# A change to a kernel

A Trainium2 kernel in raw Bass. Each change is traced through the code before it is run; then its result is given, and at the end why.

## The inputs

From the reference program:

~~~python
D_MODEL = 1024
BATCH = 1
SEQ = 256
DEPTH = 2
CHUNK = 64
GLA_HEADS = 4
GLA_DK = 64
GLA_DV = 128
GLA_RANK = 16
GLA_TAU = 16.0
RET_HEADS = 4
RET_DK = 128
RET_DV = 128
ROPE_BASE = 10000.0
D_FF = 2816
N_EXPERTS = 8
TOP_K = 2
D_FF_EXPERT = 1408
EPS = 1e-6
GLA_QK = GLA_HEADS * GLA_DK
GLA_V = GLA_HEADS * GLA_DV
RET_QK = RET_HEADS * RET_DK
RET_V = RET_HEADS * RET_DV
MIX_WIDTH = GLA_V + RET_V
IN_SPLITS = (GLA_QK, GLA_QK, GLA_V, GLA_V, GLA_RANK, RET_QK, RET_QK, RET_V, RET_V)
IN_WIDTH = sum(IN_SPLITS)
N_DENSE = (DEPTH + 1) // 2
N_MOE = DEPTH // 2
F32 = jnp.float32
GRID_W = 64
CTX_LEN = 256
N_MIXERS = 2
N_A = (DEPTH + 1) // 2
N_B = DEPTH // 2
N_MOD = 9
CONV_DIM = D_MODEL
CONV_W = 3
MLA_HEADS = 8
QK_NOPE = 128
QK_ROPE = 64
QK_HEAD = QK_NOPE + QK_ROPE
V_HEAD = 128
Q_LORA = 256
KV_LORA = 128
QK_SCALE = QK_HEAD ** -0.5
Q_BLOCK = 128
_drawn_inputs = setup_inputs
def setup_inputs(seed=0):
    out = dict(first_inputs(seed))
    for name, value in second_inputs(seed + 1).items():
        if name != "x":
            out[name + "_2"] = value
    return out
def setup_inputs(seed=0):
    import zlib
    import numpy as np
    out = dict(_drawn_inputs(seed))
    spreads = {}
    factors = {'norm_mix_g': 3.217,
     'norm_ffn_g': 2.972,
     'gla_b_alpha': 4.737,
     'gla_norm_g': 8.0,
     'ret_gn_g': 4.397,
     'ret_gn_b': 4.259,
     'ctx_2': 4.111,
     'mla_g_qa_2': 8.0,
     'mla_g_kva_2': 6.75,
     'mla_g_q_2': 8.0,
     'mla_g_k_2': 8.0}
    for name, (base, spread) in spreads.items():
        noise = np.random.default_rng([zlib.crc32(name.encode()), seed]).standard_normal(out[name].shape)
        drawn = base * np.exp(spread * noise) if base else spread * noise
        out[name] = __import__('jax').numpy.asarray(drawn.astype(out[name].dtype))
    for name, factor in factors.items():
        out[name] = (out[name] * factor).astype(out[name].dtype)
    return out
~~~

## The kernel

This version passes the check below. Parts that the changes do not touch are left out, as marked.

~~~python
from contextlib import ExitStack
import numpy as np
import concourse.bass as bass
from concourse import mybir
F32 = mybir.dt.float32
F32R = mybir.dt.float32r
I32 = mybir.dt.int32
U32 = mybir.dt.uint32
ALU = mybir.AluOpType
ACT = mybir.ActivationFunctionType
PE = mybir.EngineType.PE
AX = mybir.AxisListType
PART = 128
D = 1024
KD = D // PART
SEQ = 256
# ... lines 17 to 21 left out
N_EXPERTS = 8
# ... lines 23 to 27 left out
RANK = 16
# ... lines 29 to 41 left out
USED0 = 1
AHEAD = 3
EXPERT_PANELS = (2 * UNITS * KD + UNITS * KD) // PANEL
# ... lines 45 to 53 stand in the diff
    ("win0", 28, 0), ("wout0", 8, 4), ("dense", 2 * EXPERT_PANELS, 2 * EXPERT_GROUPS),
    ("win1", 28, 0), ("wout1", 8, 4), ("moe", N_EXPERTS * MOE_PANELS, 0),
    ("ffn00", 2 * EXPERT_PANELS, 2 * EXPERT_GROUPS), ("conv_cu", 16, 8), ("conv_b", 8, 4), ("conv_out", 8, 4),
# ... lines 57 to 71 left out
    return (KD if q in NARROW else PANEL) * PART
SET0 = {"wout0": 1, "dense": 2, "wout1": 3, "ffn00": 4, "conv_out": 5, "ffn01": 6, "ffn10": 7, "mla_o": 8}
# ... lines 74 to 78 left out
NORM_OF = ("win0", "dense", "win1", "moe", "ffn00", "ffn00", "conv_cu", "ffn01", "ffn10", "mla", "ffn11")
# ... lines 80 to 82 left out
for _name, _n in [("mix_g", 16), ("ffn_g", 16), ("ada_b", 96), ("mod_b", 144),
# ... lines 84 to 141 left out
ROOT_D = float(D) ** -0.5
TWO_PI = 2.0 * np.pi
PI_HI = float(np.float32(6.28125))
PI_MID = float(np.float32(TWO_PI - PI_HI))
PI_LO = float(np.float32(TWO_PI - PI_HI - PI_MID))
ROUND = float(1.5 * 2 ** 23)
PI_MAX = float(np.nextafter(np.float32(np.pi), np.float32(0)))
def build(nc, wstream, adastream, c_rows, c_column, vecs, consts, xT, ctxT, pos, w_ga, w_alpha, router, out, last="end"):
    ctx = ExitStack()
    with ctx:
# ... lines 152 to 157 left out
        mod1 = sb("mod1", [PART, 2, 48])
        with ExitStack() as s:
            wga = sb("wga", [PART, 2, KD, RANK], F32, s)
        mod2 = sb("mod2", [PART, 2, 72, 2])
        amp1 = sb("amp1", [PART, 2, 2, KD])
        with ExitStack() as s:
            wroute_lo = sb("wroute_lo", [PART, KD, N_EXPERTS], F32R, s)
        amp2 = sb("amp2", [PART, 2, 3, KD, 2])
        with ExitStack() as s:
            wroute = sb("wroute", [PART, KD, N_EXPERTS], F32, s)
# ... lines 168 to 217 left out
        with ExitStack() as s:
# ... lines 219 to 243 left out
            with ExitStack() as s2:
# ... lines 245 to 248 left out
                wga_hi = sb("wga_hi", [PART, 2, KD, RANK], F32R, s2)
                wga_lo = sb("wga_lo", [PART, 2, KD, RANK], F32R, s2)
                wroute_hi = sb("wroute_hi", [PART, KD, N_EXPERTS], F32R, s2)
# ... lines 252 to 258 left out
        with ExitStack() as s:
            ada_first = sb("ada_first", [PART, ADA_FIRST, D], F32, s)
        PS = ctx.enter_context(nc.psum_tensor("PS", [PART, 8, 512], F32))
# ... lines 262 to 266 left out
        def V(name, i, n=1):
            return vec[:, VEC[name][0] + i:VEC[name][0] + i + n]
        def C(name):
            return (con if name in EVERYWHERE else con1)[:, CONST[name][0]:CONST[name][0] + CONST[name][1]]
        ident, ones = C("ident"), C("ones")
        cond_column = root[:, 24:24 + KD]
        SHIFT_BANK = 5
        def carve(big, at, sizes):
            views = {}
            for name, shape in sizes:
                n = int(np.prod(shape))
                v = big[:, at:at + n]
# ... lines 279 to 304 left out
        posi, angle, turns, red = (angles_in[:, i, :] for i in range(4))
# ... lines 306 to 321 left out
        x_in, ctx_in, small_in, late_in = sem("x_in"), sem("ctx_in"), sem("small_in"), sem("late_in")
# ... lines 323 to 326 left out
        ada_first_in = [sem(f"ada_first_in{i}") for i in range(ADA_FIRST // ADA_PAIR)]
        ada_done = sem("ada_done")
# ... lines 329 to 340 left out
        def S(name):
            if name not in named:
                named[name] = sem(name)
            return named[name]
# ... lines 345 to 363 left out
        def norm1(layer, which):
            return (SEQ, lambda c, s: amp1[:, layer, which, c:c + 1],
                    lambda c, s: mod1[:, layer, 24 * which + c:24 * which + c + 1])
# ... lines 367 to 377 left out
        FOLDED = (2, 10)
        LAST_SPLIT = {1: "dense", 2: "win1", 3: "moe", 10: "ffn11"}
# ... lines 380 to 386 stand in the diff
        def runs(name):
            return last == "end" or ORDER.index(name) < ORDER.index(last)
        n_panels = P0[last] + AHEAD
        n_ada1 = (ADA1 - ADA_FIRST + 30 * runs("dense") + 18 * runs("win1")) // ADA_SLOTS
        n_ada2 = (MOE_ADA * runs("moe") + sum(FFN[n][1] * FFN[n][3][1] for n in ("ffn00", "ffn01", "ffn10") if runs(n))) // ADA_SLOTS
# ... lines 392 to 412 left out
        def _(sp):
# ... lines 414 to 416 left out
            sp.dma_start(wga[:, :, :, :], w_ga).then_inc(small_in, 16)
            def first_panel(q):
                sp.dma_start(raw[:, q, 0:width(q)], wstream[q, :, 0:width(q)]).then_inc(raw_in[q], 16)
            def first_pair(j):
                pair = adastream[ADA_PAIR * j:ADA_PAIR * j + ADA_PAIR].rearrange("a p n -> p a n")
                sp.dma_start(ada_first[:, ADA_PAIR * j:ADA_PAIR * j + ADA_PAIR, :], pair).then_inc(ada_first_in[j], 16)
            sp.wait_ge(ada_first_in[0], 16)
            first_panel(0)
            first_panel(1)
            sp.wait_ge(ada_first_in[2], 16)
            for j in range(4, 8):
                first_pair(j)
            for q in (2, 3):
                first_panel(q)
# ... lines 431 to 441 stand in the diff
                    sp.dma_start(raw[:, q % RAW_SLOTS, 0:width(q)], wstream[q, :, 0:width(q)]).then_inc(raw_in[q % RAW_SLOTS], 16)
            stream(RAW_SLOTS, 2 * SLOT)
# ... lines 444 to 463 left out
        def _(pool):
            pool.wait_ge(ada_first_in[8], 16)
            for j in range(ADA_SLOTS):
                pool.dma_start(ada[:, j, :], adastream[ADA_FIRST + j]).then_inc(ada_in[j], 16)
            with nc.gpsimd.Fori(1, n_ada1) as r:
                for j in range(ADA_SLOTS):
                    pool.wait_ge(ada_done, ADA_SLOTS * r + (ADA_FIRST - ADA_SLOTS + j + 1))
                    src = adastream[bass.ds(ADA_SLOTS * r + (ADA_FIRST + j), 1)].rearrange("a p n -> p (a n)")
                    pool.dma_start(ada[:, j, :], src).then_inc(ada_in[j], 16)
            if n_ada2:
                for j in range(ADA_SLOTS):
                    pool.wait_ge(ada_done, 2 * ADA1 - ADA_SLOTS + j + 1)
                    pool.dma_start(ada[:, j, :], adastream[2 * ADA1 + j]).then_inc(ada_in[j], 16)
                pool.dma_start(cond[:, :, :], c_rows[:, 1:3, :]).then_inc(cond2_in, 16)
                with nc.gpsimd.Fori(1, n_ada2) as r:
                    for j in range(ADA_SLOTS):
                        pool.wait_ge(ada_done, 2 * ADA_SLOTS * r + (2 * ADA1 - 2 * ADA_SLOTS + 2 * j + 2))
                        src = adastream[bass.ds(ADA_SLOTS * r + (2 * ADA1 + j), 1)].rearrange("a p n -> p (a n)")
                        pool.dma_start(ada[:, j, :], src).then_inc(ada_in[j], 16)
        @block.scalar
        def _(act):
            step = [0]
            def link(ins):
                step[0] += 1
                ins.then_inc(act_step, 1)
                act.wait_ge(act_step, step[0])
# ... lines 490 to 606 left out
                def splits(r, g):
                    while nxt[0] < moe_ahead(r, g):
                        split_hi(p0 + nxt[0])
                        nxt[0] += 1
# ... lines 611 to 708 left out
            for j in range(4):
                pair = adastream[ADA_PAIR * j:ADA_PAIR * j + ADA_PAIR].rearrange("a p n -> p a n")
                act.dma_start(ada_first[:, ADA_PAIR * j:ADA_PAIR * j + ADA_PAIR, :], pair).then_inc(ada_first_in[j], 16)
# ... lines 712 to 722 left out
            nc.scalar.activation(wga_hi[:, :, :, :], wga[:, :, :, :], ACT.Copy).then_inc(S("ga_hi"), 1)
            roots(0)
            def first_modulate():
                for c in range(KD):
# ... lines 727 to 730 left out
                        act.wait_ge(h_ready, c - 1)
                    for dst, ready in ((h_hi[SEQ][:, c, :], h_hi_ready), (stage_b[:, c % 2, 0:SEQ], h_full_ready)):
# ... lines 733 to 742 stand in the diff
            def mixer(l):
                p = P0[f"win{l}"]
                def splits(first, end):
                    for q in range(first, end):
                        split_hi(p + q)
# ... lines 748 to 758 left out
                def head_squares(src, bank0, col, ready):
                    for j in range(2):
                        for h in range(HEADS):
                            i = HEADS * j + h
                            w = slice(PART * h, PART * h + PART)
                            x = PS[:, bank0 + j, w] if src is None else src[:, i, :]
                            junk = m["on_gla"][:, i, :] if src is None else m["junk"][:, i, :]
                            ins = nc.scalar.activation(junk, x, ACT.Square, scale=RET_DK ** -0.5,
# ... lines 767 to 778 stand in the diff
                nc.scalar.activation(m["ln"], m["ln"], ACT.Ln, bias=1.0).then_inc(S("ln_ready"), 1)
                splits(9, 10)
                projected(5, 4, 6, "rq_out")
# ... lines 782 to 787 stand in the diff
                for f in range(2):
                    for c in range(SEQ // CHUNK):
# ... lines 790 to 820 left out
                for h in range(HEADS):
                    ins = nc.scalar.activation(m["or"][:, h, :], PS[:, h // 2, SEQ * (h % 2):SEQ * (h % 2) + SEQ], ACT.Identity,
                                               scale=V("gn_g", HEADS * l + h), bias=V("gn_b", HEADS * l + h))
# ... lines 824 to 831 left out
            for l, ff in enumerate(("dense", "moe")):
# ... lines 833 to 871 left out
            if runs("mla"):
# ... lines 873 to 876 left out
                nc.scalar.activation(ckv_hi[:, :], PS[:, 2, :], ACT.Identity, scale=V("kva_g", 0)).then_inc(S("mla_scaled"), 1)
                for f in range(2):
                    nc.scalar.activation(cq_hi[:, f, :], PS[:, f, 0:SEQ], ACT.Identity, scale=V("qa_g", f))
# ... lines 880 to 918 left out
                def query_tile(j):
                    bank = q_bank(j)
                    nc.scalar.activation(qn_hi[:, 4 * j:4 * j + 4, :], PS[:, bank:bank + 2, :].rearrange("p b (h t) -> p (b h) t", h=2),
                                         ACT.Copy, scale=V("q_g", 0)).then_inc(S("mla_scaled"), 1)
# ... lines 923 to 931 left out
                def keys_high(i):
                    for h in (2 * i, 2 * i + 1):
                        act.wait_ge(S("mla_turned"), MLA_TURNED["k_turned", h + 1])
                        nc.scalar.activation(kn[:, h, :], PS[:, turn_bank(h + h // 2), :], ACT.Copy, scale=V("k_g", 0)).then_inc(S("mla_scaled"), 1)
# ... lines 936 to 971 left out
        def _(dve):
            step = [0]
            def link(ins):
                step[0] += 1
                ins.then_inc(dve_step, 1)
                dve.wait_ge(dve_step, step[0])
            def split_lo(q, dp=0, n=None):
                n = n or width(q)
                dve.wait_ge(hi_split, q + 1 + dp)
                if q >= SLOTS - 1:
                    dve.wait_ge(panel_used, USED0 + q - SLOTS + 1 + dp)
                nc.vector.tensor_tensor(wlo[:, (q + dp) % SLOTS, 0:n], raw[:, (q + dp) % RAW_SLOTS, 0:n], whi[:, (q + dp) % SLOTS, 0:n].bitcast(F32),
                                        ALU.subtract).then_inc(lo_split, 1)
# ... lines 985 to 987 left out
            def add_squares(T, g, group):
                dve.wait_ge(sq_done, SQ0[group] + g + 1)
                if g > 1:
                    dve.wait_ge(acc_done, ACC0[group] + g - 1)
                nc.vector.tensor_tensor(stage_b[:, :, 0:T], stage_b[:, :, 0:T], stage_a[:, :, 0:T], ALU.add).then_inc(acc_done, 1)
# ... lines 993 to 999 left out
            def modulation(t, weights, cols, first, di=0, bank=6):
                for k, col in enumerate(cols):
                    waste = weights if k == len(cols) - 1 else PS[:, bank:bank + 2, :].rearrange("p a b -> p (a b)")
                    if first + k:
                        dve.wait_ge(ada_done, first + k + di)
                    nc.vector.scalar_tensor_tensor(out=waste, in0=weights, scalar=1.0, in1=cond[:, k, :], op0=ALU.mult, op1=ALU.mult,
                                                   accum_out=col).then_inc(ada_done, 1)
            def ring_tile(t, cols, first, rounds_on=0, di=0):
                r = t - ADA_FIRST
                dve.wait_ge(ada_in[r % ADA_SLOTS], 16 * (r // ADA_SLOTS + 1) + rounds_on)
                modulation(t, ada[:, r % ADA_SLOTS, :], cols, first, di)
            def norm(n):
# ... lines 1012 to 1026 left out
                for c in range(KD + 1):
# ... lines 1028 to 1030 left out
                    if c:
                        dve.wait_ge(h_full_ready, b + c)
                        nc.vector.tensor_tensor(h_lo[T][:, c - 1, :], stage_b[:, (c - 1) % 2, 0:T],
                                                h_hi[T][:, c - 1, :].bitcast(F32), ALU.subtract).then_inc(h_ready, 1)
                    if n == 10 and c == 2:
                        split_lo(P0["ffn11"] + 1)
                    if n in LAST_SPLIT and c == 4:
                        split_lo(P0[LAST_SPLIT[n]] + 2)
            def halved_norm(n, name, banks, gate, following, later):
# ... lines 1040 to 1060 left out
                def low(c, half):
                    cols = HALF[half]
                    dve.wait_ge(h_full_ready, KD * modulated(n, half) + c + 1)
                    nc.vector.tensor_tensor(h_lo[BOTH][:, c, cols], stage_b[:, c % 2, cols], h_hi[BOTH][:, c, cols].bitcast(F32),
                                            ALU.subtract).then_inc(h_ready, 1)
# ... lines 1066 to 1072 left out
                split_lo(p_end + 1)
# ... lines 1074 to 1078 left out
                for c in range(KD + 1):
# ... lines 1080 to 1088 left out
                    if c == 4:
                        split_lo(p_end + 2)
                    if c == (4 if name == "conv_out" else 5):
                        mean_half(1)
                    if c == 6 and later:
                        split_lo(p_end + 3)
# ... lines 1095 to 1102 left out
            def mods1(l, which, lo, hi):
                dve.wait_ge(ada_done, ADA1 * l + hi)
                link(nc.vector.tensor_tensor(mod1[:, l, lo:hi], mod1[:, l, lo:hi], V("ada_b", ADA1 * l + lo, hi - lo), ALU.add))
                for w in which:
                    ins = nc.vector.scalar_tensor_tensor(out=amp1[:, l, w, :], in0=mod1[:, l, 24 * w + 8:24 * w + 16], scalar=1.0,
                                                         in1=V(("mix_g", "ffn_g")[w], KD * l, KD), op0=ALU.add, op1=ALU.mult)
                link(ins)
            def mods2(l, parts):
                lo, hi = 24 * parts[0], 24 * parts[-1] + 24
                dve.wait_ge(ada_done, 2 * ADA1 + 2 * ADA2 * l + 2 * hi)
                link(nc.vector.tensor_tensor(mod2[:, l, lo:hi, :], mod2[:, l, lo:hi, :],
                                             V("mod_b", 72 * l + lo, hi - lo).unsqueeze(2).broadcast_to([PART, hi - lo, 2]), ALU.add))
                for w in parts:
                    nc.vector.scalar_tensor_tensor(out=amp2[:, l, w, :, :], in0=mod2[:, l, 24 * w + 8:24 * w + 16, :], scalar=1.0,
                                                   in1=V("g2", 24 * l + 8 * w, KD).unsqueeze(2).broadcast_to([PART, KD, 2]),
# ... lines 1118 to 1126 left out
            def linear_out(name, T, gate):
                for g in range(4):
                    if g < 3:
                        split_lo(P0[name] + 2 * g + AHEAD)
                        split_lo(P0[name] + 2 * g + AHEAD + 1)
                    if g >= 2:
                        add_squares(T, g - 1, SET0[name])
# ... lines 1134 to 1144 left out
            def ffn(name, gate, mods=None):
                e0, n, T, beside = FFN[name]
                p0 = P0[name]
                full = PANEL * PART
                def splits(first, last, i):
                    for q in range(first, last + 1):
                        split_lo(p0 + q, EXPERT_PANELS * i, full)
                def beside_tile(done, i):
# ... lines 1153 to 1159 stand in the diff
                for i in range(n):
                    nxt, done, last = AHEAD, 0, i == n - 1 and name in SET0
                    for u in range(UNITS):
# ... lines 1163 to 1169 left out
                        nc.vector.tensor_tensor(hid_lo[T][:, u, :], stage_b[:, u % 2, 0:T], hid_hi[T][:, u, :].bitcast(F32),
                                                ALU.subtract).then_inc(hid_ready, 1)
                        if u:
                            splits(nxt, 2 * KD * (u + 1) // PANEL + AHEAD, i)
                            nxt = max(nxt, 2 * KD * (u + 1) // PANEL + AHEAD + 1)
# ... lines 1175 to 1180 stand in the diff
                        if g < 3 or not halved:
                            splits(nxt, first + 1 + AHEAD - (last and g == 3), i)
# ... lines 1183 to 1185 left out
                        if g >= 2 and last:
                            add_squares(T, g - 1, SET0[name])
# ... lines 1188 to 1205 left out
            def angles():
                link(nc.vector.tensor_copy(angle, posi.bitcast(I32)))
                link(nc.vector.tensor_scalar(angle, angle, C("inv_freq"), None, ALU.mult))
                link(nc.vector.tensor_scalar(turns, angle, 1.0 / TWO_PI, ROUND, ALU.mult, ALU.add))
                link(nc.vector.tensor_scalar(turns, turns, ROUND, None, ALU.subtract))
# ... lines 1211 to 1228 stand in the diff
                                             V("ada_b", KD + 4 * part, 4), ALU.add))
                link(nc.vector.scalar_tensor_tensor(out=amp1[:, 0, 0, c], in0=mod1[:, 0, KD + 4 * part:KD + 4 * part + 4], scalar=1.0,
                                                    in1=V("mix_g", 4 * part, 4), op0=ALU.add, op1=ALU.mult))
            def first_xhat(c):
                nc.vector.tensor_tensor(stage_a[:, c % 2, 0:SEQ], X[:, c, 0:SEQ], PS[:, BC_BANK, 0:SEQ], ALU.mult).then_inc(xhat_ready, 1)
            def first_low(c):
# ... lines 1235 to 1246 stand in the diff
                spare = iter(ADA_BESIDE[l])
                def splits(first, end):
                    for q in range(first, end):
                        split_lo(p + q)
                def heads_of(banks):
                    return PS[:, banks:banks + 2, :].rearrange("p b (h d) -> p (b h) d", h=HEADS)
                splits(4 if l == 0 else 3, 6)
                dve.wait_ge(panel_used, USED0 + p + 4)
# ... lines 1255 to 1273 stand in the diff
                splits(10, 11)
                ada_tiles(l, next(spare))
                dve.wait_ge(S("ln_ready"), l + 1)
                link(nc.vector.scalar_tensor_tensor(out=m["cum_a"], in0=m["zb"], scalar=0.0, in1=m["ln"], op0=ALU.min, op1=ALU.subtract))
# ... lines 1278 to 1336 left out
                for c, bank in enumerate((0, 1, 4)):
                    for f in range(2):
                        for hh in range(2):
                            r = slice(64 * hh, 64 * hh + 64)
# ... lines 1341 to 1377 left out
                for c, bank in enumerate((0, 1, 4)):
                    if c == 0:
                        link(nc.vector.tensor_copy(rs[:, 0, :], PS[:, bank, :]))
                        continue
                    for h in range(HEADS):
                        w = slice(PART * h, PART * h + PART)
                        ins = nc.vector.scalar_tensor_tensor(out=rs[:, c, w], in0=rs[:, c - 1, w], scalar=float(gammas()[h] ** CHUNK),
# ... lines 1385 to 1406 left out
                for h in range(HEADS):
                    ins = nc.vector.scalar_tensor_tensor(out=m["og"][:, h, :], in0=PS[:, (4, 7)[h // 2], SEQ * (h % 2):SEQ * (h % 2) + SEQ],
                                                         scalar=V("gla_g", HEADS * l + h), in1=prj[:, 12 + h, :], op0=ALU.mult, op1=ALU.mult)
                ins.then_inc(S("gla_gated"), 1)
                splits(30, 31)
# ... lines 1412 to 1418 stand in the diff
                nc.vector.tensor_tensor(m["or"], m["or"], prj[:, 16:20, :], ALU.mult).then_inc(S("ret_gated"), 1)
                dve.wait_ge(S("ret_hi"), l + 1)
                nc.vector.tensor_tensor(h_lo[SEQ][:, HEADS:2 * HEADS, :], m["or"], h_hi[SEQ][:, HEADS:2 * HEADS, :].bitcast(F32),
                                        ALU.subtract).then_inc(S("ret_ready"), 1)
                splits(32, 35)
                splits(35, 36)
                for g in range(4):
                    if g >= 2:
                        splits(34 + g, 35 + g)
                        add_squares(SEQ, g - 1, SET0[f"wout{l}"])
                    for k in range(2):
                        dve.wait_ge(panel_used, USED0 + p + 28 + (4 + g if g < 3 else 7 + k))
                        t = 2 * g + k
                        ins = nc.vector.scalar_tensor_tensor(out=X[:, t, 0:SEQ], in0=PS[:, WOUT_BANKS[t], 0:SEQ], scalar=mod1[:, l, 16 + t:17 + t],
# ... lines 1433 to 1436 left out
            def route_gaps():
                for t in range(2):
# ... lines 1439 to 1444 left out
                    nc.vector.tensor_tensor(g[:, 24:25], g[:, 9:10], g[:, 8:9], ALU.subtract).then_inc(S("routed"), 1)
# ... lines 1446 to 1467 left out
            def route_ranks():
# ... lines 1469 to 1471 left out
                link(nc.vector.scalar_tensor_tensor(out=key, in0=count, scalar=float(N_EXPERTS), in1=iota, op0=ALU.mult, op1=ALU.subtract))
                link(nc.vector.tensor_scalar(key[:, 0:1], key[:, 0:1], float(N_EXPERTS * (SEQ + 1)), None, ALU.add))
# ... lines 1474 to 1490 left out
            def moe():
                p0 = P0["moe"]
                nxt, tiles_done = [AHEAD], [0]
                def gate(t):
                    return mod1[:, 1, 40 + t:41 + t]
                def splits_to(end):
                    while nxt[0] < end:
                        split_lo(p0 + nxt[0])
                        nxt[0] += 1
                def splits(r, g):
                    splits_to(moe_ahead(r, g))
                def mod2_tile():
                    t = 2 * ADA1 + tiles_done[0]
                    tiles_done[0] += 1
                    ring_tile(t, [mod2[:, 0, t - 2 * ADA1:t - 2 * ADA1 + 1, k] for k in range(2)], 2 * t - 2 * ADA1)
# ... lines 1506 to 1512 left out
                for r in range(DENSE):
                    for g in range(UNITS + 4):
# ... lines 1515 to 1520 left out
                        if g < UNITS:
# ... lines 1522 to 1525 left out
                            nc.vector.tensor_tensor(hid_lo[SEQ][:, g, :], stage_b[:, g % 2, 0:SEQ], hid_hi[SEQ][:, g, :].bitcast(F32),
                                                    ALU.subtract).then_inc(S("moe_hid"), 1)
# ... lines 1528 to 1592 left out
                for i in range(SPARSE):
                    r = DENSE + i
                    def few_low(v):
                        dve.wait_ge(S("few_hi"), 6 * i + v + 1)
                        n = 2 if v < 5 else 1
                        nc.vector.tensor_tensor(few_lo[:, 2 * v:2 * v + n, :].rearrange("p u t -> p (u t)"), PS[:, 3, 0:n * PART],
                                                few_hi[:, 2 * v:2 * v + n, :].rearrange("p u t -> p (u t)").bitcast(F32), ALU.subtract).then_inc(S("few_lo"), 1)
# ... lines 1600 to 1614 left out
                    for j in range(4):
# ... lines 1616 to 1635 left out
                        if j % 2:
                            b = j // 2
                            dve.wait_ge(S("fy_hi"), 2 * i + b + 1)
                            nc.vector.scalar_tensor_tensor(out=fy_lo[:, 512 * b:512 * b + 512].rearrange("p (a n) -> p a n", a=2),
                                                           in0=PS[:, 4 + 2 * b:6 + 2 * b, 0:SEQ], scalar=rt[:, 304 + i:305 + i],
                                                           in1=fy_hi[:, 512 * b:512 * b + 512].rearrange("p (a n) -> p a n", a=2).bitcast(F32),
                                                           op0=ALU.mult, op1=ALU.subtract).then_inc(S("fy_lo"), 1)
                few_result(SPARSE - 1, 1)
                split_lo(P0["ffn00"] + 2)
            def final_norm():
# ... lines 1646 to 1654 left out
                for c in range(KD + 1):
# ... lines 1656 to 1658 left out
                    if c:
                        dve.wait_ge(h_full_ready, b + c)
                        nc.vector.tensor_tensor(h_lo[BOTH][:, c - 1, 0:SEQ], stage_b[:, (c - 1) % 2, 0:SEQ],
                                                h_hi[BOTH][:, c - 1, 0:SEQ].bitcast(F32), ALU.subtract).then_inc(h_ready, 1)
# ... lines 1663 to 1668 left out
            def latent():
# ... lines 1670 to 1673 left out
                nc.vector.scalar_tensor_tensor(out=ckv_lo[:, :], in0=PS[:, 2, :], scalar=V("kva_g", 0), in1=ckv_hi[:, :].bitcast(F32),
                                               op0=ALU.mult, op1=ALU.subtract).then_inc(S("mla_steps"), 1)
                kr = stage_b[:, 0, :]
                nc.vector.tensor_scalar(kr, PS[:, 3, :], V("k_g", 1), None, ALU.mult).then_inc(S("mla_steps"), 1)
# ... lines 1678 to 1696 left out
                split_lo(p0 + 6)
# ... lines 1698 to 1714 left out
                split_lo(p0 + 7)
                key_sums(2).then_inc(S("mla_steps"), 1)
                split_lo(p0 + 8)
# ... lines 1718 to 1724 left out
                def query_low(j):
# ... lines 1726 to 1731 left out
                    nc.vector.scalar_tensor_tensor(out=qn_lo[:, 4 - 4 * j:8 - 4 * j, :], in0=PS[:, bank:bank + 2, :].rearrange("p b (h t) -> p (b h) t", h=2),
                                                   scalar=V("q_g", 0), in1=qn_hi[:, 4 * j:4 * j + 4, :].bitcast(F32), op0=ALU.mult,
                                                   op1=ALU.subtract).then_inc(S("mla_steps"), 1)
                def query_rotary():
# ... lines 1736 to 1738 left out
                    nc.vector.tensor_scalar(qr[:, :, :], PS[:, bank:bank + 2, :].rearrange("p b (h t) -> p (b h) t", h=2), V("q_g", 1), None,
# ... lines 1740 to 1772 left out
                def key_low(h):
# ... lines 1774 to 1778 left out
                    nc.vector.scalar_tensor_tensor(out=kn_lo[h], in0=PS[:, turn_bank(h + h // 2), :], scalar=V("k_g", 0), in1=kn[:, h, :].bitcast(F32),
                                                   op0=ALU.mult, op1=ALU.subtract).then_inc(S("mla_steps"), 1)
# ... lines 1781 to 1786 left out
                for h in range(MLA_HEADS + 2):
# ... lines 1788 to 1803 left out
                    if h >= 2:
                        k = h - 2
                        dve.wait_ge(S("head_hi"), k + 1)
                        nc.vector.tensor_tensor(h_lo[SEQ][:, k, :], PS[:, 4 + k % 2, 0:SEQ], h_hi[SEQ][:, k, :].bitcast(F32),
                                                ALU.subtract).then_inc(S("head_ready"), 1)
                    if h in (2, 4, 6):
# ... lines 1810 to 1846 stand in the diff
            first_xhat(5)
            split_lo(2)
# ... lines 1849 to 1851 left out
            split_lo(3)
# ... lines 1853 to 1855 left out
            for l, ff in enumerate(("dense", "moe")):
# ... lines 1857 to 1860 left out
                if runs(ff):
                    norm(2 * l + 1)
                    if ff == "dense":
                        ffn(ff, lambda t, s: mod1[:, l, 40 + t:41 + t])
                        mods1(1, (0,), 0, 30)
# ... lines 1866 to 1872 left out
            if runs("conv_cu"):
# ... lines 1874 to 1877 left out
                for f in range(KD):
                    q = P0["conv_cu"] + 2 * f
                    if f:
                        split_lo(q + AHEAD)
                    split_lo(q + AHEAD + 1)
# ... lines 1883 to 1886 left out
                def y_low(k):
                    dve.wait_ge(S("y_hi"), k + 1)
                    nc.vector.tensor_tensor(y_lo[:, k, :], stage_b[:, k % 2, :], y_hi[:, k, :].bitcast(F32),
                                            ALU.subtract).then_inc(evacuated if k % 2 else S("y_even"), 1)
                for k in range(KD):
                    split_lo(P0["conv_b"] + k + AHEAD)
                    t = stage_a[:, k % 2, :].rearrange("p (s t) -> p s t", s=2)
                    link(nc.vector.tensor_scalar(t, zc[:, k, :, 0:SEQ], V("conv", k), None, ALU.mult))
                    for tap in (1, 2):
                        link(nc.vector.scalar_tensor_tensor(out=t, in0=zc[:, k, :, tap:tap + SEQ], scalar=V("conv", KD * tap + k),
# ... lines 1897 to 1919 left out
        def _(pe):
# ... lines 1921 to 1925 left out
            def weights(q, tile):
                w = slice(PART * tile, PART * tile + PART)
                return whi[:, q % SLOTS, w], wlo[:, q % SLOTS, w]
            def stay_warm(bank, count, n=512):
                for _ in range(count):
                    mm(PS[:, bank, 0:n], ones, con[:, 0:n], start=True, stop=True)
            def first_shift(t):
                pe.wait_ge(ada_first_in[t // ADA_PAIR], 16)
                for k in range(KD):
                    ins = mm(PS[:, SHIFT_BANK, ADA_ORDER[t]:ADA_ORDER[t] + 1], ada_first[:, t, PART * k:PART * k + PART],
                             cond_column[:, k:k + 1], start=k == 0, stop=k == KD - 1)
                ins.then_inc(S("first_shift"), 1)
            def norm(n):
                T = NORMS[n][0]
                bank = 0 if n in (7, 10) else 2
# ... lines 1941 to 1943 left out
                if n in FOLDED:
# ... lines 1945 to 1947 left out
                    for t in range(w):
                        tok = slice(PART * t, PART * t + PART)
                        for j, part in enumerate((stage_b[:, 0, tok], stage_a[:, 1, tok])):
                            ins = mm(PS[:, LAST_BANK, t:t + 1], part, ones[:, 0:1], start=j == 0, stop=j == 1)
                    ins.then_inc(sumsq_ready, 1)
                else:
                    pe.wait_ge(acc_done, ACC0[NORM_SET[n]] + 2)
                    pe.wait_ge(sq_done, SQ0[NORM_SET[n]] + 4)
                    for t in range(w):
                        tok = slice(PART * t, PART * t + PART)
                        for j, part in enumerate((stage_b[:, 0, tok], stage_b[:, 1, tok], stage_a[:, 0, tok])):
                            ins = mm(PS[:, BC_BANK, SUMS + t:SUMS + t + 1], part, ones[:, 0:1], start=j == 0, stop=j == 2)
# ... lines 1960 to 1963 left out
                    for t in range(w):
                        ins = mm(PS[:, LAST_BANK, t:t + 1], stage_a[:, 1, PART * t:PART * t + PART], ones[:, 0:1], start=True, stop=True)
# ... lines 1966 to 1977 stand in the diff
                pe.wait_ge(sq_done, SQ0[group] + 5 + 2 * half)
                for t in range(2):
                    tok = slice(SEQ * half + PART * t, SEQ * half + PART * t + PART)
                    for j, part in enumerate((stage_b[:, 0, tok], stage_a[:, 1, tok])):
                        ins = mm(PS[:, LAST_BANK, 2 * half + t:2 * half + t + 1], part, ones[:, 0:1], start=j == 0, stop=j == 1)
# ... lines 1983 to 2049 left out
            def ffn(name, norm_of_h):
                e0, n, T, _ = FFN[name]
# ... lines 2052 to 2054 left out
                for i in range(n):
# ... lines 2056 to 2090 left out
                    cols, half = (slice(SEQ, BOTH), 1) if halved else (slice(0, SEQ if by_halves else T), 0)
# ... lines 2092 to 2140 left out
            pe.sem_inc(ada_done, len(ON_PE))
            pe.wait_ge(S("column_ready"), 1)
            first_shift(0)
            first_shift(2)
            pe.wait_ge(small_in, 48)
            def mixer(l):
# ... lines 2147 to 2154 left out
                def values(panel):
                    for j in range(4):
                        q = p + panel + j
                        pe.wait_ge(lo_split, q + 1)
                        for k in (2 * j, 2 * j + 1):
                            w = slice(512 * (k % 2), 512 * (k % 2) + 512)
                            for t in range(2):
                                tok = slice(PART * t, PART * t + PART)
# ... lines 2163 to 2165 left out
                def head_outputs(ret, bank0):
                    sc, state = (m["sr"], m["rs"]) if ret else (m["sc"], m["gs"])
                    for j in range(2):
                        for h in range(HEADS):
                            w = slice(PART * h, PART * h + PART)
                            mm(PS[:, bank0 + j, w], sc[:, j, w], val[:, j, 512 * ret + PART * h:512 * ret + PART * h + PART],
                               start=True, stop=False, skip_group_check=True)
                            for c in (2 * j, 2 * j + 1):
                                if c == 0:
                                    continue
                                tok = slice(CHUNK * c, CHUNK * c + CHUNK)
                                rows = slice(64 * (c % 2), 64 * (c % 2) + 64)
# ... lines 2178 to 2188 left out
                if l == 0:
                    pe.wait_ge(S("ga_lo"), 1)
                for k in range(KD):
                    if k % 2 == 0:
                        pe.wait_ge(lo_split, p + k // 2 + 1)
                    tiles = [(PS[0:RANK, 4, 0:SEQ], (wga_hi[:, l, k, :], wga_lo[:, l, k, :]))]
                    tiles += [(PS[:, o, 0:SEQ], weights(p + k // 2, 4 * (k % 2) + o)) for o in range(4)]
                    ins = chunk_passes(2 * l, k, [(o, left, (hi[:, k, :], lo[:, k, :])) for o, left in tiles])
# ... lines 2197 to 2203 stand in the diff
                    pe.wait_ge(late_in, 80)
                for f in range(2):
# ... lines 2206 to 2227 left out
                for j in range(2):
                    tok = slice(PART * j, PART * j + PART)
                    for h in range(HEADS):
                        r = slice(64 * (h % 2), 64 * (h % 2) + 64)
# ... lines 2232 to 2244 left out
                for c, bank in enumerate((0, 1, 4)):
                    r, j = slice(64 * (c % 2), 64 * (c % 2) + 64), c // 2
# ... lines 2247 to 2250 left out
                for j in range(2):
                    tok = slice(PART * j, PART * j + PART)
# ... lines 2253 to 2266 left out
                for c, bank in enumerate((0, 1, 4)):
                    r, j = slice(64 * (c % 2), 64 * (c % 2) + 64), c // 2
                    for h in range(HEADS):
                        w = slice(PART * h, PART * h + PART)
# ... lines 2271 to 2313 left out
            def place(i, part):
                pe.wait_ge(S("fy_lo"), 2 * i + part + 1)
                for f in range(4 * part, 4 * part + 4):
# ... lines 2317 to 2338 left out
            def moe():
# ... lines 2340 to 2409 left out
                def turn_tokens(g):
                    t, part = divmod(g - 1, 2)
# ... lines 2412 to 2716 left out
    return panels(np.concatenate([up, down], axis=1), SLOT)
# ... lines 2718 to 2722 left out
        out.append(panels(k_major(tiles(np.concatenate([gq, gk, rq, rk], axis=1))), KD))
        out.append(panels(tiles(np.concatenate([gv, rv], axis=1), 512), KD))
        out.append(panels(tiles(np.concatenate([gr, rg], axis=1)), KD))
# ... lines 2726 to 2741 left out
    out.append(panels(k_major(np.stack([c, u], axis=2).reshape(PART, -1, KD, PART)), KD))
# ... lines 2743 to 2799 left out
~~~

## The check

Each version is built for the chip and then run in the instruction-level simulator with its race detector on. The run must end, and the outputs must be finite and agree with the reference within bounds. A version can fail by a data race, a semaphore race, a deadlock, NaN or inf, wrong values, a read of memory that it has not written, or a refusal by the build. The simulator fills memory that was never written with NaN and refuses most reads of bytes that still belong to an earlier tile. The race detector takes semaphore waits and drains, with what follows from them, as order. Queue order serves between TensorE's matmuls and transposes, except in the row-tile case below; on another engine it does not order a compute instruction's write after an earlier compute instruction's read, whatever the distance. It also counts as data races, when nothing orders them, two engines on one PSUM bank and 32-partition quadrant, reads included; two matmuls from different row tiles of one tiling mode into one bank and quadrant; and two Pool instructions in which different Q7 cores both read or both write the same 16 partitions, the cores being counted from each operand's start partition. A wait on an engine's compute instruction covers its earlier compute instructions. Most reads of SBUF or PSUM bytes last written under another tensor's name are refused, padding included.

## Change 1, to the kernel above

~~~diff
--- before.py
+++ after.py
@@ -45,9 +45,10 @@
 EXPERT_GROUPS = UNITS + KD // 2
 ADA_SLOTS = 3
 ADA_FIRST = 18
+LATE_GATES = 8
 ADA_PAIR = 2
 ADA_ORDER = (0, 8, 1, 9, 2, 10, 3, 11, 4, 12, 5, 13, 6, 14, 7, 15, 16, 17)
-ON_PE = (0, 2, 4, 8)
+ON_PE = (0, 2, 8, 10)
 EARLY = 2 * PART
 ADA1, ADA2 = 6 * KD, 9 * KD
 PHASES = [
@@ -380,7 +381,7 @@
         def most(n):
             return {0: 1, 1: 2, 3: 3}[n]
         HALF = (slice(0, SEQ), slice(SEQ, BOTH))
-        FFN = {"dense": (0, 2, SEQ, (ADA1, 15)),
+        FFN = {"dense": (0, 2, SEQ, (ADA1 - LATE_GATES, 15 + LATE_GATES // 2)),
                "ffn00": (2, 2, BOTH, (2 * ADA1 + 3 * KD, 3 * KD)), "ffn01": (4, 2, BOTH, (2 * ADA1 + ADA2, 18)),
                "ffn10": (6, 2, BOTH, (2 * ADA1 + ADA2 + 36, 18)), "ffn11": (8, 2, SEQ, None)}
         ORDER = [n for n, _, _ in PHASES]
@@ -431,11 +432,11 @@
             sp.dma_start(walpha[:, :, :], w_alpha).then_inc(late_in, 16)
             sp.dma_start(posi.bitcast(I32), pos).then_inc(late_in, 16)
             sp.dma_start(con1[:, :], consts[:, CONSTS:CONSTS + CONSTS1]).then_inc(late_in, 16)
-            first_panel(4)
-            first_pair(8)
-            first_panel(5)
             sp.dma_start(wroute[:, :, :], router).then_inc(late_in, 16)
             sp.dma_start(con[:, EARLY:CONSTS], consts[:, EARLY:CONSTS]).then_inc(late_in, 16)
+            first_panel(4)
+            first_panel(5)
+            first_pair(8)
             def stream(first, end):
                 for q in range(first, end):
                     sp.wait_ge(lo_split, q - RAW_SLOTS + 1)
@@ -733,10 +734,8 @@
                         nc.scalar.activation(dst, stage_a[:, c % 2, 0:SEQ], ACT.Identity, scale=amp1[:, 0, 0, c:c + 1],
                                              bias=mod1[:, 0, c:c + 1]).then_inc(ready, 1)
             def trigonometry():
-                act.wait_ge(S("angle_reduced"), 1)
+                act.wait_ge(S("angles_ready"), 1)
                 nc.scalar.activation(trig[:, 1, :], red, ACT.Sin)
-                nc.scalar.activation(turns, red, ACT.Abs).then_inc(S("angle_abs"), 1)
-                act.wait_ge(S("angle_cos"), 1)
                 nc.scalar.activation(trig[:, 0, :], angle, ACT.Sin).then_inc(S("trig_ready"), 1)
                 act.wait_ge(late_in, 80)
                 nc.scalar.activation(wroute_hi[:, :, :], wroute[:, :, :], ACT.Copy).then_inc(S("route_hi"), 1)
@@ -767,12 +766,7 @@
                                                        accum_out=ms[:, col + i:col + i + 1])
                     link(ins)
                     nc.scalar.activation(root[:, col:col + 8], ms[:, col:col + 8], ACT.Sqrt, bias=C("eps")).then_inc(S(ready), 1)
-                if l == 0:
-                    splits(4, 7)
-                    trigonometry()
-                    splits(7, 9)
-                else:
-                    splits(3, 9)
+                splits(4 if l == 0 else 3, 9)
                 act.wait_ge(S("z_ready"), l + 1)
                 link(nc.scalar.activation(m["ln"], m["zb"], ACT.Abs))
                 link(nc.scalar.activation(m["ln"], m["ln"], ACT.Exp, scale=-1.0))
@@ -782,6 +776,8 @@
                 splits(10, 11)
                 projected(7, 6, 7, "rq_out")
                 splits(11, 12)
+                if l == 0:
+                    trigonometry()
                 act.wait_ge(S("cum_ready"), l + 1)
                 nc.scalar.activation(m["eb"], m["cum_a"], ACT.Exp)
                 nc.scalar.activation(m["enb"], m["cum_a"], ACT.Exp, scale=-1.0)
@@ -1153,7 +1149,7 @@
                     t, per = beside[0] + done, beside[1]
                     t += per * i
                     if name == "dense":
-                        ring_tile(t, [mod1[:, 1, t - ADA1:t - ADA1 + 1]], t)
+                        ring_tile(t, [mod1[:, t // ADA1, t % ADA1:t % ADA1 + 1]], t)
                     else:
                         l, at = divmod(t - 2 * ADA1, ADA2)
                         ring_tile(t, [mod2[:, l, at:at + 1, k] for k in range(2)], 2 * t - 2 * ADA1)
@@ -1175,6 +1171,10 @@
                         while beside and done < beside[1] * 5 * (u + 1) // (6 * UNITS):
                             beside_tile(done, i)
                             done += 1
+                    if name == "dense" and i == 0:
+                        late_gates = mod1[:, 0, ADA1 - LATE_GATES:ADA1]
+                        dve.wait_ge(ada_done, ADA1)
+                        link(nc.vector.tensor_tensor(late_gates, late_gates, V("ada_b", ADA1 - LATE_GATES, LATE_GATES), ALU.add))
                     for g in range(KD // 2):
                         first = 2 * KD * UNITS // PANEL + 2 * g
                         halved = last and name in HALVED
@@ -1211,18 +1211,18 @@
                 link(nc.vector.scalar_tensor_tensor(out=red, in0=turns, scalar=-PI_HI, in1=angle, op0=ALU.mult, op1=ALU.add))
                 link(nc.vector.scalar_tensor_tensor(out=red, in0=turns, scalar=-PI_MID, in1=red, op0=ALU.mult, op1=ALU.add))
                 link(nc.vector.scalar_tensor_tensor(out=red, in0=turns, scalar=-PI_LO, in1=red, op0=ALU.mult, op1=ALU.add))
-                nc.vector.tensor_scalar(red, red, PI_MAX, -PI_MAX, ALU.min, ALU.max).then_inc(S("angle_reduced"), 1)
-                dve.wait_ge(S("angle_abs"), 1)
-                nc.vector.tensor_scalar(angle, turns, -1.0, float(np.pi / 2), ALU.mult, ALU.add).then_inc(S("angle_cos"), 1)
+                link(nc.vector.tensor_scalar(red, red, PI_MAX, -PI_MAX, ALU.min, ALU.max))
+                link(nc.vector.scalar_tensor_tensor(out=turns, in0=red, scalar=-1.0, in1=red, op0=ALU.mult, op1=ALU.max))
+                nc.vector.tensor_scalar(angle, turns, -1.0, float(np.pi / 2), ALU.mult, ALU.add).then_inc(S("angles_ready"), 1)
             def first_product(t):
                 dve.wait_ge(ada_first_in[t // ADA_PAIR], 16)
                 modulation(t, ada_first[:, t, :], [mod1[:, 0, ADA_ORDER[t]:ADA_ORDER[t] + 1]], t + len([p for p in ON_PE if p > t]), bank=0)
             def first_mods(part):
-                dve.wait_ge(ada_done, (9, 2 * KD)[part])
-                dve.wait_ge(S("first_shift"), (3, 4)[part])
-                summed = slice(4 * part, (3, 5)[part])
+                dve.wait_ge(ada_done, (10, 2 * KD)[part])
+                dve.wait_ge(S("first_shift"), (2, 4)[part])
+                summed = slice(4 * part, 4 * part + 2)
                 nc.vector.tensor_tensor(mod1[:, 0, summed], PS[:, SHIFT_BANK, summed], V("ada_b", 0, KD)[:, summed], ALU.add)
-                kept = slice((3, 5)[part], 4 * part + 4)
+                kept = slice(4 * part + 2, 4 * part + 4)
                 nc.vector.tensor_tensor(mod1[:, 0, kept], mod1[:, 0, kept], V("ada_b", 0, KD)[:, kept], ALU.add)
                 c = slice(4 * part, 4 * part + 4)
                 link(nc.vector.tensor_tensor(mod1[:, 0, KD + 4 * part:KD + 4 * part + 4], mod1[:, 0, KD + 4 * part:KD + 4 * part + 4],
@@ -1235,12 +1235,15 @@
                 dve.wait_ge(h_full_ready, c + 1)
                 nc.vector.tensor_tensor(h_lo[SEQ][:, c, :], stage_b[:, c % 2, 0:SEQ], h_hi[SEQ][:, c, :].bitcast(F32),
                                         ALU.subtract).then_inc(h_ready, 1)
-            next_ada = [ADA_FIRST, 30]
+            next_ada = [2 * KD, 30]
             def ada_tiles(l, n):
                 for t in range(next_ada[l], next_ada[l] + n):
+                    if l == 0 and t < ADA_FIRST:
+                        first_product(t)
+                        continue
                     ring_tile(ADA1 * l + t, [mod1[:, l, t:t + 1]], ADA1 * l + t)
                 next_ada[l] += n
-            ADA_BESIDE = ((2, 1, 1, 2, 1, 3, 2, 2, 1, 1, 1, 5, 3, 2, 3), (2, 1, 1, 1, 1, 1, 1, 1, 1, 1, 1, 3, 2, 1, 0))
+            ADA_BESIDE = ((0, 1, 1, 2, 1, 3, 2, 2, 1, 1, 1, 4, 2, 1, 2), (2, 1, 1, 1, 1, 1, 1, 1, 1, 1, 1, 3, 2, 1, 0))
             def mixer(l):
                 p = P0[f"win{l}"]
                 prj, val, t1, t2 = m["prj"], m["val"], m["t1"], m["t2"]
@@ -1255,19 +1258,15 @@
                 nc.vector.tensor_copy(m["ga"], PS[0:RANK, 4, 0:SEQ]).then_inc(S("ga_copied"), 1)
                 for i in range(2):
                     nc.vector.tensor_copy(prj[:, 2 * i:2 * i + 2, :], PS[:, 2 * i:2 * i + 2, 0:SEQ]).then_inc(S("gqk_out"), 1)
-                if l == 0:
-                    dve.wait_ge(late_in, 80)
-                    angles()
-                    for t in (ADA_FIRST - 2, ADA_FIRST - 1):
-                        first_product(t)
-                    dve.wait_ge(S("route_hi"), 1)
-                    nc.vector.tensor_tensor(wroute_lo[:, :, :], wroute[:, :, :], wroute_hi[:, :, :].bitcast(F32), ALU.subtract)
                 splits(6, 8)
                 dve.wait_ge(S("z_done"), l + 1)
                 for f in range(2):
                     ins = nc.vector.tensor_scalar(m["zb"][:, f, :], PS[:, 5, SEQ * f:SEQ * f + SEQ], V("alpha_b", 2 * l + f), None, ALU.add)
                 ins.then_inc(S("z_ready"), 1)
                 splits(8, 9)
+                if l == 0:
+                    dve.wait_ge(late_in, 80)
+                    angles()
                 ada_tiles(l, next(spare))
                 splits(9, 10)
                 ada_tiles(l, next(spare))
@@ -1412,7 +1411,10 @@
                 dve.wait_ge(S("gla_hi"), l + 1)
                 nc.vector.tensor_tensor(og_lo[:, :, :], m["og"], og_hi[:, :, :].bitcast(F32), ALU.subtract).then_inc(S("gla_ready"), 1)
                 ada_tiles(l, next(spare))
-                mods1(l, (1,), (2 * KD, 30)[l], ADA1)
+                mods1(l, (1,), (2 * KD, 30)[l], (ADA1 - LATE_GATES, ADA1)[l])
+                if l == 0:
+                    dve.wait_ge(S("route_hi"), 1)
+                    nc.vector.tensor_tensor(wroute_lo[:, :, :], wroute[:, :, :], wroute_hi[:, :, :].bitcast(F32), ALU.subtract)
                 splits(31, 32)
                 dve.wait_ge(S("ret_affine"), l + 1)
                 dve.wait_ge(S("gate_out"), 4 * l + 4)
@@ -1810,37 +1812,39 @@
                         split_lo(p0 + 8 + h // 2)
             nc.vector.memset(ms[:, 34:35], 0.0).then_inc(evacuated, 1)
             nc.vector.memset(ms[:, 35:36], 0.0).then_inc(evacuated, 1)
-            for g in range(1, KD // 2 - 1):
-                add_squares(SEQ, g, 0)
             dve.wait_ge(cond_ready, 1)
             first_product(1)
+            add_squares(SEQ, 1, 0)
+            add_squares(SEQ, 2, 0)
+            for t in (3, 4, 5):
+                first_product(t)
+            dve.wait_ge(S("ga_hi"), 1)
+            nc.vector.tensor_tensor(wga_lo[:, :, :, :], wga[:, :, :, :], wga_hi[:, :, :, :].bitcast(F32),
+                                    ALU.subtract).then_inc(S("ga_lo"), 1)
+            first_product(6)
             dve.wait_ge(small_in, 48)
             dve.wait_ge(most_summed, most(0))
             link(nc.vector.tensor_scalar(ms[:, 0:2], PS[:, BC_BANK, SUMS:SUMS + 2], EPS, None, ALU.add))
             dve.wait_ge(sumsq_ready, nth(0))
             nc.vector.tensor_tensor(ms[:, 0:2], ms[:, 0:2], PS[:, LAST_BANK, 0:2], ALU.add).then_inc(ms_ready, 1)
-            first_product(3)
+            first_product(7)
             dve.wait_ge(root_ready, nth(0))
             link(nc.vector.reciprocal(rstd[:, 0:2], root[:, 0:2]))
             spread(diag[:, 0:2, :], rstd[:, 0:2], 2).then_inc(diag_ready, 1)
-            dve.wait_ge(S("ga_hi"), 1)
-            nc.vector.tensor_tensor(wga_lo[:, :, :, :], wga[:, :, :, :], wga_hi[:, :, :, :].bitcast(F32),
-                                    ALU.subtract).then_inc(S("ga_lo"), 1)
-            for t in (5, 6, 7):
-                first_product(t)
-            split_lo(0)
             first_mods(0)
             dve.wait_ge(bc_ready, nth(0))
             first_xhat(0)
             first_xhat(1)
+            split_lo(0)
             first_low(0)
             first_xhat(2)
             first_low(1)
             split_lo(1)
             first_xhat(3)
             first_low(2)
+            first_product(9)
             first_low(3)
-            for t in range(9, 2 * KD):
+            for t in range(11, 2 * KD):
                 first_product(t)
             first_mods(1)
             first_xhat(4)
@@ -1966,12 +1970,12 @@
                     ins.then_inc(sumsq_ready, 1)
                 if n:
                     stay_warm(bank, 5, PART)
-                else:
-                    first_shift(4)
                 pe.wait_ge(diag_ready, nth(n))
                 mm(PS[:, BC_BANK, 0:T], ones, stage_b[:, 1, 0:T], start=True, stop=True).then_inc(bc_ready, 1)
                 if n:
                     stay_warm(bank, 3 + T // PART, PART)
+                else:
+                    first_shift(8)
             def half_sums(n, half):
                 group = NORM_SET[n]
                 pe.wait_ge(acc_done, ACC0[group] + 4 + half)
@@ -2197,7 +2201,7 @@
                     if k % 2:
                         ins.then_inc(panel_used, 1)
                     if l == 0 and k == 1:
-                        first_shift(8)
+                        first_shift(10)
                 tile(4, 6, 0)
                 pe.wait_ge(S("ga_copied"), l + 1)
                 if l == 0:
~~~

### Trace

1. Hunks in diff order.
- Constants: `LATE_GATES = 8`, `ON_PE = (0, 2, 8, 10)`.
- FFN: the dense entry's `beside` becomes (40, 19).
- SP: router and consts DMAs go ahead of panels 4 and 5, and of pair 8.
- ACT: `trigonometry` waits `angles_ready` and loses the Abs; it moves behind `splits(11, 12)`.
- DVE `beside_tile`: column index into `mod1` by t // 48 and t % 48.
- DVE ffn: bias add on `mod1[:, 0, 40:48]`.
- DVE `angles`: the absolute value is made on DVE.
- DVE `first_mods`: wait values (10, 16) and (2, 4), new `summed`/`kept` slices, of which `summed` reads PSUM bank 5.
- DVE `ada_tiles`: starts at tile 16, new `ADA_BESIDE` row.
- DVE mixer: `angles`, tiles 16 and 17 and `wroute_lo` move later.
- DVE start: the products, `wga_lo` and `split_lo(0)` are reordered.
- PE: `first_shift(4)` in norm 0 is removed; `first_shift(8)` goes after the broadcast matmul; `first_shift(10)` is at k == 1.

2. Does the `ada_done` chain still count? PE starts it with `pe.sem_inc(ada_done, len(ON_PE))`, giving 4. `first_product` waits t plus the number of PE tiles above t. Tile 1 waits 4, tile 3 waits 5, tiles 4, 5, 6, 7 wait 6, 7, 8, 9, leaving 10. Tile 9 waits 9 + 1 = 10 and leaves 11; tile 11 waits 11; tile 15 waits 15 and leaves 16. `first_mods(0)` wants 10, `first_mods(1)` wants 16. Every wait is met by earlier DVE work.

3. Do the columns agree? ADA_ORDER puts tiles 0, 2, 8, 10 in columns 0, 1, 4, 5. Part 0 sums 0:2 from PSUM and keeps 2:4, which DVE tiles 4 and 6 made; the scale columns 8 to 11 come from tiles 1, 3, 5, 7. Part 1 sums 4:6 and keeps 6:8, from tiles 12 and 14; columns 12 to 15 come from 9, 11, 13, 15. The values are consistent.

4. The later tiles. The new row sums to 0+1+1+2+1+3+2+2+1+1+1+4+2+1+2 = 24, so tiles 16 to 39 run in mixer 0, and `mods1` waits 40 on layer 0. The dense phase covers 40 to 40 + 38 - 1 = 77, and `mods1(1, (0,), 0, 30)` waits 48 + 30 = 78. The total still equals that of the ring, whose `n_ada1` is unchanged. The late-gate add waits 48, that is 8 tiles into expert 0; with UNITS = 11 (not printed, but the loop gives 19·5//6 = 15 at the last u), 15 exceeds 8. The wait is served by DVE's own earlier instructions.

5. Is `modulation(..., bank=0)` a hazard when tiles 16 and 17 run inside the mixer? `cols` has one entry, so k == len(cols) - 1 and `waste = weights`: the product is written in place in `ada_first`, and PSUM is not touched. Whether another buffer overlaps `ada_first` by that point lies in left-out allocation lines.

6. `angles`. `link` now follows the clamp and the max(-red, red), so each dependent step waits its predecessor; `angles_ready` is raised by the last, and ACT's wait on it covers `red` and `angle`. The removed handshakes `angle_abs` and `angle_cos` served only the Abs that ACT no longer does. `wroute_lo` keeps its `route_hi` wait.

7. Start-up order on DVE. `wga_lo` waits `ga_hi`, which ACT raises before `roots(0)`, and DVE's `ms_ready` comes after it; no printed ACT line before that activation needs `ms_ready`. The ACT squares need `add_squares` 1 and 2, which DVE issues earlier. No cycle appears. The SP reorder leaves `late_in` at a total of 80.

8. PSUM bank 5 now. `first_mods(0)` reads it on DVE: `nc.vector.tensor_tensor(mod1[:, 0, summed], PS[:, SHIFT_BANK, summed], ...)`, after `dve.wait_ge(S("first_shift"), 2)`. That value is reached by tiles 0 and 2, which PE runs before norm 0. Which PE write to bank 5 comes next, and what holds it until this read ends?

9. In norm(0) PE does `pe.wait_ge(diag_ready, nth(n))`, the matmul into BC_BANK, then `first_shift(8)`. That function waits only `pe.wait_ge(ada_first_in[t // ADA_PAIR], 16)`, here `ada_first_in[4]`, a load SP issues after `ada_first_in[2]`. It then writes `PS[:, SHIFT_BANK, 4:5]`, bank 5 on all 128 partitions, with eight matmuls.

10. On DVE the order is `spread(...).then_inc(diag_ready, 1)`, then `first_mods(0)`. The semaphore that releases PE is therefore raised before the read of bank 5, not after it. `first_mods(0)` waits 2, not 3, so it does not follow `first_shift(8)` either. Nothing in either direction connects the two: the DVE read and the PE write are both allowed once `diag_ready` is up.

11. Could disjoint columns (0:2 against 4) save it? The Trainium skill's PSUM page says the collision is by bank and 32-partition quadrant, whatever the address, so columns do not separate them; the check counts this as a data race too.

12. Did the earlier arrangement have the same gap? There `first_shift(4)` stood before the `diag_ready` wait and `first_mods(0)` waited 3, so the read followed that write; `first_shift(8)` came after chunk 1 of the mixer, whose inputs come from `first_low`, later than `first_mods(0)` on DVE. The new `first_shift(10)` at k == 1 is still behind such chunk work. Only the moved `first_shift(8)` loses its order.

13. Weighing. The arithmetic, counts and waits elsewhere hold on the printed lines, and no deadlock or build refusal appears. The unordered pair on bank 5 exists on every schedule, since no semaphore chain joins it, and it comes in the first norm. The forecast is a data race between DVE's `first_mods(0)` read and PE's `first_shift(8)` write.

Verdict before the run: it fails with a data race (chance of passing: 5 in 100).

### Result

The version failed with a data race.

~~~text
PsumBankConflict: PSUM bank conflict (core 0): PE WRITE(PS) and the earlier DVE READ(PS) both use PSUM bank 5, partitions 0-31, and nothing orders them: the earlier instruction is DVE instruction #16 and engine PE is only synchronized with DVE instructions through #15.
Prior Instruction I-5645 : DVE TensorTensor wait:S[first_shift]>=2 out=[dt.float32@mod1_set:[[96, 128], [1, 2]]] in=[dt.float32@PS_set+2560:[[4096, 128], [1, 2]], dt.float32@tables_set+32:[[1286, 128], [1, 2]]] op=AluOpType.add 
Current Instruction I-10751 :  PE Matmult wait:S[ada_first_in4]>=16 out=[dt.float32@PS_set+2564:[[4096, 128], [1, 1]]] in=[dt.float32@root_set+24:[[32, 128], [1, 1]], dt.float32@ada_first_set+8192:[[18432, 128], [1, 128]]] start_tensor_calc=True stop_tensor_calc=False tile_size=(128, 128) tile_position=(0, 0) 
~~~

## Trying a fix

Steps 8 to 10 found this: the `PsumBankConflict` pairs I-5645, the bank 5 read in `first_mods(0)` waiting `first_shift>=2`, with I-10751, a matmul of the moved `first_shift(8)` waiting `ada_first_in4`. PE knows DVE only through #15; the read is #16. PE needs a wait raised after that read: the first `xhat_ready`.

~~~diff
--- before.py
+++ after.py
@@ -1976,4 +1976,5 @@
                     stay_warm(bank, 3 + T // PART, PART)
                 else:
+                    pe.wait_ge(xhat_ready, 1)
                     first_shift(8)
             def half_sums(n, half):
~~~

`first_xhat(0)` follows `first_mods(0)` on DVE, so `xhat_ready` at 1 covers the bank 5 read. It needs only `bc_ready`, which PE raises before the new wait, so no cycle forms, and the `first_shift` counts stay 2 and 4. `first_shift(10)` still follows. The remaining risk is a second fault the first one hid: tiles 16 and 17, the angles and `wroute_lo` now use their buffers later, and not all of their overlaps are printed. Chance of passing: 80 in 100.

The patched version passed the check.

The pass confirms that a PE wait raised behind the bank 5 read cures the fault in the simulator; the patched version was not run on a chip. PE now also waits for the rest of `first_mods(0)` and `first_xhat(0)`; an increment on the read itself would ask less. "It needs only `bc_ready`" is false: `first_mods(0)`, ahead of it on DVE, waits `ada_done` and `first_shift`, both served earlier.

## Why change 1 failed

The deciding rule, from the check and from the Trainium skill's PSUM page, is by bank and 32-partition quadrant, so disjoint columns do not help. Before the change, PE issued `first_shift(4)` ahead of its `diag_ready` wait and the DVE read waited for it, while `first_shift(8)` stood behind mixer chunks fed by `first_low`. A chip would be exposed as well: the page reports `PSUM_COLLISION` and wrong reads when the two overlap in time; not run.

The trace in hindsight. The forecast was right, and for the right cause. Steps 8 to 11 decided it. One sentence of step 6 is wrong: `angle_cos` did not serve only the Abs, since ACT's Sin of `angle` waited on it; `angles_ready` now gives that order, so the step's conclusion stands.

Recounted, the `ada_done` waits 4, 5, 6 to 9, 10 and 11 hold, as does the row sum of 24. Step 2's last sentence overlooks tile 1, whose wait of 4 is met by PE's `sem_inc`. The value of UNITS is not printed, but step 4's count of 15 does not depend on it, since UNITS cancels at the last u. Step 7 rests on left-out ACT lines, step 5 on left-out allocation lines, and step 12 partly on the unprinted body of `chunk_passes`. The patched version keeps those parts and passes, which settles the doubts of steps 5 and 7, and of step 4's wait, for the simulator.

To carry over. When a PE matmul group is moved, look for every access by DVE or ACT to the same PSUM bank and quadrant, reads included. As long as they share that bank and quadrant, waits or drains, with what follows from them, must put each before or after the group; a semaphore raised ahead of the access does not put the access first, and disjoint columns do not order the two.
